# A change to a kernel

A Trainium2 kernel in raw Bass. Each change is traced through the code before it is run; then its result is given, and at the end why.

## The inputs

From the reference program:

~~~python
D_MODEL = 1024
BATCH = 1
SEQ = 512
DEPTH = 1
DEC_BATCH = 8
DEC_SEQ = 4
PAST_LEN = 4096
PAGE_SIZE = 128
H_RET = 4
DK_RET = D_MODEL // H_RET
DV_RET = 2 * DK_RET
D_RET_QK = H_RET * DK_RET
D_RET_V = H_RET * DV_RET
RET_CHUNK = 128
ROPE_BASE = 10000.0
GN_EPS = 1e-5
D_RNN = 1536
RNN_BLOCK = 128
N_RNN_BLOCKS = D_RNN // RNN_BLOCK
CONV_W = 4
LRU_C = 8.0
D_FF = -(-8 * D_MODEL // (3 * 256)) * 256
RMS_EPS = 1e-6
IN_WIDTHS = (D_RET_QK, D_RET_QK, D_RET_V, D_RET_V, D_RNN, D_RNN)
N_IN = sum(IN_WIDTHS)
SPLITS = tuple(int(s) for s in np.cumsum(IN_WIDTHS)[:-1])
kernel_name = "retnet_rglru_parallel_gated_decoder_step"
~~~

The reference program's inputs, by name, type and shape:

~~~text
x_prompt: float32 [1, 512, 1024]
x_sample: float32 [8, 4, 1024]
state_ret: float32 [1, 8, 4, 256, 512]
state_rnn_h: float32 [1, 8, 1536]
state_rnn_conv: float32 [1, 8, 3, 1536]
c_prompt: float32 [1, 1024]
c_sample: float32 [8, 1024]
w_ada: float32 [1, 1024, 6144]
b_ada: float32 [1, 6144]
norm_pre_mix: float32 [1, 1024]
norm_post_mix: float32 [1, 1024]
norm_pre_ffn: float32 [1, 1024]
norm_post_ffn: float32 [1, 1024]
w_in: float32 [1, 1024, 9216]
ret_gn_w: float32 [1, 2048]
w_br_ret: float32 [1, 2048, 1024]
conv_w: float32 [1, 4, 1536]
conv_b: float32 [1, 1536]
w_rg_a: float32 [1, 12, 128, 128]
b_rg_a: float32 [1, 1536]
w_rg_x: float32 [1, 12, 128, 128]
b_rg_x: float32 [1, 1536]
lru_param: float32 [1, 1536]
w_br_rnn: float32 [1, 1536, 1024]
w_mgate: float32 [1, 1024, 2048]
b_mgate: float32 [1, 2048]
w_out: float32 [1, 1024, 1024]
w_ffn_in: float32 [1, 1024, 5632]
w_ffn_out: float32 [1, 2816, 1024]
~~~

## The kernel

This version passes the check below. Parts that the changes do not touch are left out, as marked.

~~~python
from contextlib import ExitStack
import math
import numpy as np
import concourse.bass as bass
from concourse import mybir
ALU = mybir.AluOpType
ACT = mybir.ActivationFunctionType
F32 = mybir.dt.float32
F32R = mybir.dt.float32r
P = 128
D = 1024
KD = D // P
SEQ = 512
NB = 8
TS = 4
NS = NB * TS
T = SEQ + NS
HALF = T // 2
NSEQ = 1 + NB
# ... lines 20 to 25 left out
FF = 2816
NF = FF // P
JT = SEQ // P
ET = DV // P
# ... lines 30 to 40 left out
CON = {}
# ... lines 42 to 47 left out
RAW = 2
# ... lines 49 to 51 left out
RING = 3
AHEAD = 2
COLS = 1024
# ... lines 55 to 57 left out
ADA_COLS = COLS // GROUPS
ROWS = 32
def gamma(h):
    return float(np.float32(1.0) - np.float32(2.0) ** np.float32(-5.0 - h))
class Plan:
    def __init__(self):
        self.slabs = []
        self.slab = {}
        self.tile = {}
        self.place = []
        self.kinds = {}
        self.ringed = []
        self.half_tile = {}
        self.steps = 0
        self.slab_end = {}
        self.tile_end = {}
        self.bank = {}
# ... lines 75 to 80 stand in the diff
        mine = self.kinds.setdefault(kind, [])
        self.place.append((kind, len(mine)))
        mine.append(len(self.slabs))
        if kind != "early":
            self.ringed.append(len(self.slabs))
        self.slabs.append((key, cols))
    def step(self, slab_key, tile_key=None):
        self.steps += 1
        if slab_key is not None:
# ... lines 90 to 97 left out
        for side, key in enumerate(keys):
# ... lines 99 to 104 left out
    def use_bank(self, key, b):
        self.bank[key] = (b, self.uses[b])
        self.uses[b] += 1
    def use_pair(self, key, p):
        self.pair[key] = (p, self.pair_uses[p])
        self.pair_uses[p] += 1
LAST_PARTS = (slice(0, 352), slice(352, T))
# ... lines 112 to 117 stand in the diff
    if h:
        after[("v", 0)].append("mean")
        after[("v", 2)].append("var")
        after.update({("br", 1): ["p0"], ("br", 3): ["sc", "b0"], ("br", 5): ["b1", "p1"], ("br", 7): ["o01", "b2"],
                      ("g", 0): ["b3", "o23", "p2"], ("g", 1): ["fs", "b4"], ("g", 2): ["b5", "p3"],
                      ("g", 3): ["b6", "os", "b7"]})
    else:
        after.update({("g", 0): ["p0", "sc", "b0"], ("g", 1): ["o01", "b1", "p1", "o2", "b2"],
# ... lines 126 to 135 left out
def later_slabs(m, part):
    first = 4 * m + 2 * part
# ... lines 138 to 148 left out
def make_plan():
    pl = Plan()
    ring = [0]
    def bank(key):
        pl.use_bank(key, 4 + ring[0] % 3)
        ring[0] += 1
    def block(b):
# ... lines 156 to 163 left out
        for half in range(2):
            bank(("mu", h, half))
    def var(h):
        for half in range(2):
# ... lines 168 to 212 left out
    for h in range(H):
        after = retention_units(h)
# ... lines 215 to 241 left out
    for name, m, half in held:
        pl.step((name, m, "w", 0), (name, m, half))
    for key in (("post", 0), ("pre2", 0), ("post", 1), ("pre2", 1)):
        bank(key)
    for half in range(2):
        for n in range(EARLY):
# ... lines 248 to 256 stand in the diff
    pl.add_tile(last)
    for i, n in enumerate(FO_PARTS):
        pl.add_slab((*last, "w", i), n * P)
    pl.step(None, (*last, 0))
    for i in range(len(FO_PARTS)):
        pl.step((*last, "w", i), (*last, 1))
    for half in range(2):
        bank(("post2", half))
    return pl
def slab_source(w, key):
# ... lines 267 to 284 left out
    return w["w_fo"][key[1], :, off:off + FO_PARTS[key[3]] * P]
def hybrid_layer_kernel(nc, w, out):
    pl = make_plan()
    def val(table, key):
        at, n = table[key]
        return slice(at, at + n)
    with ExitStack() as top:
        def sem(name):
            return top.enter_context(nc.semaphore(name))
# ... lines 294 to 299 stand in the diff
        w_hi = sb(top, "w_hi", [P, RING, COLS], F32R)
        w_lo = sb(top, "w_lo", [P, RING, COLS], F32R)
        vec = sb(top, "vec", [P, NVEC])
        con = sb(top, "con", [P, NCON])
        mod = sb(top, "mod", [P, 48, NSEQ])
# ... lines 305 to 371 left out
        turning = ExitStack()
        v3 = sb(turning, "v3", [P, ET, 3 * NS])
        k3 = sb(turning, "k3", [P, 2, 3 * NS])
        turning.close()
        f_out = pm[:, 0:2 * DV].rearrange("p (d e) -> p d e", d=2)
# ... lines 377 to 386 stand in the diff
        early_hi = sb(early, "early_hi", [P, 2 * EARLY, COLS], F32R)
        early_raw0 = sb(early, "early_raw0", [P, 4, COLS])
        sb(early, "first_a_lo", [P, (NF + EARLY) * T - EARLY * T - (2 * EARLY + 4) * COLS])
# ... lines 390 to 395 stand in the diff
        ffn.close()
        vec_in, con_in, rg_in = sem("vec_in"), sem("con_in"), sem("rg_in")
        x_loaded = [sem(f"x_loaded{i}") for i in range(4)]
        ada_in = [sem(f"ada_in{i}") for i in range(FIRST_BLOCKS * KD)]
        late_in = [sem(f"late_in{i}") for i in range(ADA_RING)]
        raw_in = [sem(f"raw_in{i}") for i in range(RAW)]
        early_in = [sem(f"early_in{i}") for i in range(2 * EARLY)]
        cosin_in, dec_in, xres_in = sem("cosin_in"), sem("dec_in"), sem("xres_in")
# ... lines 404 to 407 left out
        hi_ready, lo_ready = sem("hi_ready"), sem("lo_ready")
        multiplied = sem("multiplied")
        taken = [sem(f"taken{i}") for i in range(2)]
        bank_full = {b: sem(f"bank_full{b}") for b in (4, 5, 6, 7)}
        bank_free = {b: sem(f"bank_free{b}") for b in (4, 5, 6, 7)}
# ... lines 413 to 422 left out
        mo_ready, half_gated = sem("mo_ready"), sem("half_gated")
        xsq_ready, h_scaled = sem("xsq_ready"), sem("h_scaled")
        modulated, h_hi_ready, h_ready = sem("modulated"), sem("h_hi_ready"), sem("h_ready")
# ... lines 426 to 430 left out
        scanned, last_saved, y_ready = sem("scanned"), sem("last_saved"), sem("y_ready")
        q_ready, k_ready, qc_ready = sem("q_ready"), sem("k_ready"), sem("qc_ready")
        k3_ready, v3_ready = sem("k3_ready"), sem("v3_ready")
        vst_ready, kst_ready = sem("vst_ready"), sem("kst_ready")
# ... lines 435 to 440 stand in the diff
        def ccol(name, i=0, n=None, rows=P):
            a, k = CON[name]
            n = k if n is None else n
            return con[0:rows, a + i:a + i + n]
        def halves(ap):
            return ap.rearrange("p (a c) -> p a c", a=2)
        def out_tile(key):
            p = pl.tile[key] % 2
            return ps[:, 2 * p:2 * p + 2, 0:HALF]
        def out_part(part):
            n = LAST_PARTS[part].stop - LAST_PARTS[part].start
            return ps[:, 2 * (pl.tile[("fo", KD - 1)] % 2) + part, 0:n]
        def out_half(key):
            pair, side = pl.half_tile[key]
# ... lines 455 to 460 stand in the diff
            return slice(half * HALF, HALF if half == 0 else SEQ)
        def parts_of(i):
            kind, n = pl.place[i]
            if kind == "early":
                return early_hi[:, n, :], early_lo[:, n, :], None
            r = pl.ringed.index(i)
            return w_hi[:, r % RING, :], w_lo[:, r % RING, :], pl.ringed[r - RING] if r >= RING else None
        def samples(ap):
            return ap[:, SEQ:T].rearrange("p (b t) -> p b t", t=TS)
        def wait_tile(eng, key):
            eng.wait_ge(multiplied, pl.tile_end[key])
        def took(key):
            return taken[pl.tile[key] % 2], pl.tile[key] // 2 + 1
        def wait_took(eng, key):
            eng.wait_ge(*took(key))
# ... lines 476 to 506 left out
        def scores(j):
            at = sum(SEQ - i * P for i in range(j))
# ... lines 509 to 524 left out
        block = top.enter_context(nc.Block())
        @block.sync
        def _(sp):
            nxt = [0]
            late = [0]
            def load_late(n):
                while late[0] < n:
# ... lines 532 to 534 left out
                    if j >= ADA_RING:
                        sp.wait_ge(late_used, j - ADA_RING + 1)
# ... lines 537 to 539 left out
            def load_to(s):
                while nxt[0] <= s and nxt[0] < len(pl.slabs):
                    i = nxt[0]
                    key, cols = pl.slabs[i]
                    place, loaded, _, last = raw_slab(i)
                    if last is not None:
                        sp.wait_ge(lo_ready, last + 1)
                    sp.dma_start(place[:, 0:cols], slab_source(w, key)).then_inc(loaded, 16)
                    nxt[0] += 1
            def load_x(i):
                sp.dma_start(x_in[:, 2 * i:2 * i + 2, :], w["x"][:, 2 * i:2 * i + 2, :]).then_inc(x_loaded[i], 16)
            sp.dma_start(con[:], w["con"]).then_inc(con_in, 16)
            load_x(0)
            sp.dma_start(vec[:], w["vec"]).then_inc(vec_in, 16)
            for i in range(1, 4):
                load_x(i)
            for n in range(FIRST_BLOCKS * KD):
                if n == KD:
                    load_to(pl.slab[("gr", 0, "w", 0)])
                sp.dma_start(ada_raw[:, n, :], w["w_ada"][n // KD, n % KD]).then_inc(ada_in[n], 16)
            load_to(pl.slab[("gr", 1, "w", 0)])
            sp.wait_ge(h_ready, KD)
            sp.wait_ge(c4_ready, 1)
            sp.dma_start(rg_w[:], w["w_rg"]).then_inc(rg_in, 16)
            def recurrences_done():
                sp.wait_ge(last_saved, NR)
                sp.wait_ge(tails_saved, NR)
                sp.wait_ge(y_ready, NR)
# ... lines 568 to 574 left out
            sp.dma_start(out["rnn"], rnn_out[:]).then_inc(stored, 16)
            load_to(pl.slab[("v", 0, 1, "w", 0)])
            rnn_memory_free(sp)
            sp.dma_start(cosin[:], w["cosin"]).then_inc(cosin_in, 16)
            for h in range(H):
                load_to(pl.slab[("k", h, 0, "w", 0)])
                if h:
                    wait_freed(sp, ("sc", h - 1, JT - 1))
                sp.dma_start(dec[:], w["dec"][h]).then_inc(dec_in, 16)
            load_to(pl.slab[("wo", KD - 2 * EARLY, "w", 0)])
# ... lines 585 to 590 stand in the diff
                for k in range(KD):
                    sp.wait_ge(y_done, KD * half + k + 1)
                    sp.dma_start(out["y"][:, k, cols], xr_[:, k, cols]).then_inc(stored, 16)
            sp.wait_ge(stored, 16 * (1 + 2 * KD))
        @block.tensor
        def _(pe):
# ... lines 597 to 600 left out
            def three_passes(dst, s, wcol, x_hi, x_lo, first, last):
                hi, lo, _ = parts_of(s)
                whi, wlo = hi[:, wcol:wcol + P], lo[:, wcol:wcol + P]
                for j, (a, b) in enumerate(((whi, x_hi), (whi, x_lo), (wlo, x_hi))):
                    for half in range(2):
                        mm = nc.tensor.matmul(dst[:, half, :], a, b[:, half * HALF:(half + 1) * HALF],
                                              start=first and j == 0, stop=last and j == 2)
                return mm
            def part_passes(dst, s, wcol, x_hi, x_lo, cols, first, last):
                hi, lo, _ = parts_of(s)
                whi, wlo = hi[:, wcol:wcol + P], lo[:, wcol:wcol + P]
# ... lines 612 to 619 stand in the diff
                    pe.wait_ge(lo_ready, s + 1)
# ... lines 621 to 626 stand in the diff
                    mm.then_inc(multiplied, 1)
                    if before_last is not None and i == len(parts) - 1:
                        before_last()
                    if after is not None:
                        after[i]()
            def take_bank(key):
                b, u = pl.bank[key]
                if u:
                    pe.wait_ge(bank_free[b], u)
# ... lines 636 to 641 left out
            def modulation(bank, k, slab, last):
                for g in range(GROUPS):
                    mm = nc.tensor.matmul(ps[g * ROWS:(g + 1) * ROWS, bank, 0:ADA_COLS], c_rows[:, k, :],
                                          slab[:, g * ADA_COLS:(g + 1) * ADA_COLS], start=k == 0, stop=k == KD - 1,
                                          skip_group_check=True)
# ... lines 647 to 680 left out
            def first_tiles(name, ks):
                key = (name, 0)
                s = pl.slab[(*key, "w", 0)]
                if ks[0] == 0:
                    claim(key)
                    pe.wait_ge(lo_ready, s + 1)
                for k in ks:
                    pe.wait_ge(h_ready, k + 1)
                    mm = three_passes(out_tile(key), s, k * P, h_hi[:, k, :], h_lo[:, k, :], k == 0, k == KD - 1)
                if ks[-1] == KD - 1:
                    mm.then_inc(multiplied, 1)
# ... lines 692 to 728 left out
            for m in range(KD):
# ... lines 730 to 737 left out
                project(("bn", m), BN_PARTS, y_hi, y_lo, y_ready if m == 0 else None, 0,
                        after=[lambda: modulate(0), lambda: modulate(1)],
                        before_last=(lambda b=b: turn_later(b)) if m and m % 2 == 0 else None)
            turn_later(ADA_BLOCKS - 1)
            def branch(h, m):
# ... lines 743 to 745 left out
                pe.wait_ge(lo_ready, s + 1)
# ... lines 747 to 751 left out
                mm.then_inc(multiplied, 1)
            def total(keys, src, ready, value):
                pe.wait_ge(ready, value)
# ... lines 755 to 798 left out
            def outputs(h, tiles):
# ... lines 800 to 803 left out
                for o in tiles:
                    dst, full = take_bank(("o", h, o))
                    for j in range(JT):
                        mm = nc.tensor.matmul(dst[:, j * P:SEQ], v_tok[:, j, o * P:(o + 1) * P],
                                              scores(j), start=j == 0, stop=j == JT - 1,
                                              skip_group_check=True)
# ... lines 810 to 819 left out
            def cross(h, pair):
# ... lines 821 to 827 left out
                for b in (2 * pair, 2 * pair + 1):
                    u = h * NB + b
                    for d in range(2):
                        g = 2 * (b % 2) + d
                        nc.tensor.matmul(ps[g * NS:(g + 1) * NS, 7, :], q_st[:, d, NS * b:NS * (b + 1)],
                                         state[:, u % STATES, d, :], start=pair == 0, stop=pair == NB // 2 - 1 and g > 0,
                                         skip_group_check=True)
# ... lines 835 to 846 left out
            def within_samples(h):
                wait_freed(pe, ("scs", h))
                wait_freed(pe, ("tvs", h))
                nc.tensor.matmul(ps[0:NS, 7, :], pms[:, :], v_raw[0:NS, :], start=False, stop=True,
                                 skip_group_check=True).then_inc(bank_full[7], 1)
# ... lines 852 to 881 left out
            for h in range(H):
                after = retention_units(h)
# ... lines 884 to 900 left out
            def claim_half(key):
                pair, side = pl.half_tile[key]
                if side == 0:
                    claim(pair)
                pe.wait_ge(lo_ready, pl.slab[(key[0], key[1], "w", 0)] + 1)
# ... lines 906 to 908 left out
            for i, key in enumerate(held_halves()):
# ... lines 910 to 914 left out
                mm.then_inc(multiplied, 1)
            add_squares(0, range(KD))
            total_part(("post", 1), cols_of(1), 2)
            for half in range(2):
                for n in range(EARLY):
# ... lines 920 to 922 left out
                    for k in range(KD):
                        if (half, n, k) == (0, EARLY - 1, 0):
                            add_squares(1, range(0, KD - 2))
                        if (half, n, k) == (0, EARLY - 1, 3):
                            add_squares(1, range(KD - 2, KD))
                        if n == 0:
                            pe.wait_ge(h_ready, KD * (1 + half) + k + 1)
                        for key in both:
# ... lines 931 to 942 stand in the diff
                k = 0
                for i, n in enumerate(FO_PARTS):
                    s = pl.slab[(*last, "w", i)]
                    pe.wait_ge(lo_ready, s + 1)
                    for j in range(n):
                        mm = part_passes(out_part(half), s, j * P, a_hi[:, k, :], a_lo[:, k, :], LAST_PARTS[half], k == 0,
                                         k == NF - 1)
                        k += 1
                    if half or i == len(FO_PARTS) - 1:
                        mm.then_inc(multiplied, 1)
# ... lines 953 to 956 left out
        def _(act):
# ... lines 958 to 961 left out
            def split_to(s):
                while nxt[0] <= s and nxt[0] < len(pl.slabs):
                    i = nxt[0]
                    cols = pl.slabs[i][1]
                    src, loaded, value, _ = raw_slab(i)
                    act.wait_ge(loaded, value)
# ... lines 968 to 973 stand in the diff
                split_to(pl.slab[(*key, "w", part)] + AHEAD)
            def evacuate(key, dst, func=ACT.Copy, **kw):
                wait_tile(act, key)
                do(A(halves(dst), out_tile(key), func, **kw), *took(key), wait=False)
            def hi_of_first(part):
                act.wait_ge(samples_ready, part + 1)
                for k in range(part * KD // 2, (part + 1) * KD // 2):
# ... lines 981 to 985 left out
                    do(A(h_hi[:, k, :], x_in[:, k, :], ACT.Copy), h_hi_ready, wait=False)
# ... lines 987 to 1008 left out
            for b in range(FIRST_BLOCKS):
                act.wait_ge(block_done, KD * (b + 1))
                do(A(ada_row0[:, b, :], ps[:, (2, 7)[b], 0:ADA_COLS], ACT.Copy), row_ready, wait=False)
# ... lines 1012 to 1033 left out
            def modulation_rows(b):
# ... lines 1035 to 1037 left out
                do(A(ada_row[:, :], ps[:, 4, 0:ADA_COLS], ACT.Copy), *pair_freed(("ad", b)), wait=False)
            act.wait_ge(h_ready, KD)
            for n in range(NR):
# ... lines 1041 to 1050 left out
                do(A(xp[:, n % 2, 3:3 + HALF], t[:, 0, :], ACT.Copy), wait=False)
                do(A(xp[:, n % 2, 3 + HALF:3 + SEQ], t[:, 1, 0:SEQ - HALF], ACT.Copy), wait=False)
                do(A(xs[:, n % 2, :, 3:3 + TS], t[:, 1, SEQ - HALF:HALF].rearrange("p (b t) -> p b t", t=TS),
                     ACT.Copy), *took(("xr", n)), wait=False)
# ... lines 1055 to 1079 left out
            def turned(key, dst, src, **kw):
                wait_full(act, key)
                do(A(dst, src, ACT.Copy, **kw), *freed(key), wait=False)
# ... lines 1083 to 1138 left out
            for h in range(H):
                after = retention_units(h)
# ... lines 1141 to 1160 left out
            for m in range(KD):
                split_to(pl.slab[("br", H - 1, m // 2, "w")] + AHEAD)
                act.wait_ge(mixed, m + 1)
                do(A(h_hi[:, m, :], acc[:, m, :], ACT.Copy), mix_hi_ready, wait=False)
            def gated(name, m, gate, added):
                t = out_tile((name, m))
                wait_tile(act, (name, m))
                if added:
                    act.wait_ge(sq_added, added)
                do(A(halves(sqn[:, m % 2, :]), t, ACT.Square), sq_ready, wait=False)
                do(A(mo[:, m, 0:HALF], t[:, 0, :], ACT.Copy, scale=gate[:, m, 0:1]), wait=False)
                do(A(mo[:, m, HALF:SEQ], t[:, 1, 0:SEQ - HALF], ACT.Copy, scale=gate[:, m, 0:1]), wait=False)
                do(A(mo[:, m, SEQ:T], t[:, 1, SEQ - HALF:HALF], ACT.Copy), *took((name, m)), wait=False)
            def gated_half(name, m, half, t, gate, added, read):
                wait_tile(act, (name, m, half))
                act.wait_ge(sq_added, added)
                do(A(sqn[:, m % 2, cols_of(half)], t, ACT.Square), sq_ready, wait=False)
                if half == 0:
                    do(A(mo[:, m, 0:HALF], t, ACT.Copy, scale=gate[:, m, 0:1]), *read, wait=False)
                    return
                do(A(mo[:, m, HALF:SEQ], t[:, 0:SEQ - HALF], ACT.Copy, scale=gate[:, m, 0:1]), wait=False)
                do(A(mo[:, m, SEQ:T], t[:, SEQ - HALF:HALF], ACT.Copy), *read, wait=False)
            def held_tile(m, half):
                key = ("wo", m, half)
                pair, side = pl.half_tile[key]
                read = took(pair) if side else (mo_ready, 1) if (m, half) == (KD - 1, 0) else (None, None)
                n = KD - len(HELD)
                added = (m - 2 if m < n + 2 else n) if half == 0 else m - 2 if m < n + 2 else KD - 1
                gated_half("wo", m, half, out_half(key), gate1, added, read)
            def square_of_sum(half, k):
                act.wait_ge(x1_ready, KD * half + k + 1)
                do(A(x1_sq[:, k, :], xr_[:, k, cols_of(half)], ACT.Square), xsq_ready, wait=False)
            def hi_of_second(half, k):
# ... lines 1194 to 1199 stand in the diff
                    act.wait_ge(a_ready, EARLY * half + n - 1)
                do(A(a_tmp[:, n % 2, cols_of(half)], out_half(("fg", n, half)), ACT.Silu), half_gated, wait=False)
            act.wait_ge(mix_ready, KD)
            states_stored(act)
            for m in range(KD - len(HELD)):
                split_to(pl.slab[("wo", m + 2, "w", 0)])
                gated("wo", m, gate1, max(m - 2, 1) if m >= 2 else 0)
            split_to(pl.slab[("wo", KD - 1, "w", 0)])
# ... lines 1208 to 1210 left out
            split_to(pl.slab[("fu", EARLY - 1, "w", 0)])
            x1 = iter(range(KD))
            for m, n in zip(HELD, (2, 3, 3)):
                held_tile(m, 1)
                for _ in range(n):
                    square_of_sum(0, next(x1))
            std(("pre2",), 0, rsn, D, eps_rms)
            std(("post",), 1, rsn, D, eps_rms)
# ... lines 1219 to 1224 stand in the diff
            silu_half(1, 0)
            for k in range(KD):
                hi_of_second(1, k)
            silu_half(2, 0)
# ... lines 1229 to 1239 stand in the diff
            ahead(("fo", KD - 1), 2)
            last = KD - 1
            for part, cols in enumerate(LAST_PARTS):
                t, end = out_part(part), min(cols.stop, SEQ)
                wait_tile(act, ("fo", last, part))
                act.wait_ge(sq_added, KD + KD - 3)
                do(A(sqn[:, last % 2, cols], t, ACT.Square), sq_ready, wait=False)
                do(A(mo[:, last, cols.start:end], t[:, 0:end - cols.start], ACT.Copy, scale=gate2[:, last, 0:1]),
                   *((None, None) if part else (mo_ready, 2)), wait=False)
# ... lines 1249 to 1253 left out
        def _(dve):
# ... lines 1255 to 1258 left out
            def split_to(s):
                while nxt[0] <= s and nxt[0] < len(pl.slabs):
                    i = nxt[0]
                    cols = pl.slabs[i][1]
                    dve.wait_ge(hi_ready, i + 1)
                    hi, lo, _ = parts_of(i)
                    V.tensor_tensor(lo[:, 0:cols], raw_slab(i)[0][:, 0:cols], hi[:, 0:cols].bitcast(F32),
                                    ALU.subtract).then_inc(lo_ready, 1)
                    nxt[0] += 1
            def ahead(key, part=0):
                split_to(pl.slab[(*key, "w", part)] + AHEAD)
# ... lines 1270 to 1276 left out
            def lo_of_input(first, x, k):
                dve.wait_ge(h_hi_ready, first + k + 1)
# ... lines 1279 to 1294 left out
            def add_bias(tile, src, g, n):
                per = ADA_COLS // P
                bias = vcol("b_ada", tile, per * n).rearrange("p (g j) -> p g j", j=per)
                parts = src[:, 0:ADA_COLS].rearrange("p (j g c) -> p g j c", j=per, c=ROWS)
# ... lines 1299 to 1304 left out
            def first_input(part):
                ks = slice(part * KD // 2, (part + 1) * KD // 2)
                dve.wait_ge(turned0, part + 1)
# ... lines 1308 to 1392 left out
            def rope(name, h, i):
# ... lines 1394 to 1400 left out
                else:
                    do(V.tensor_tensor(halves(rot[:, 0, :]), x, sin, ALU.mult), wait=False)
                    do(V.tensor_tensor(halves(rot[:, 1, :]), x, cos, ALU.mult), *took((name, h, 1)))
                    do(V.tensor_tensor(dst[:, 0, :], dst[:, 0, :], rot[:, 0, :], ALU.subtract), wait=False)
# ... lines 1405 to 1419 left out
            def add_tiles(h):
                wait_full(dve, ("os", h))
                parts = ps[:, pl.bank[("os", h)][0], :].rearrange("p (e g c) -> p e c g", e=ET, c=NS)
# ... lines 1423 to 1455 left out
            def mix_last(m):
# ... lines 1457 to 1461 left out
                do(V.tensor_tensor(acc[:, m, :], acc[:, m, :], ga, ALU.add), mixed, wait=False)
# ... lines 1463 to 1500 left out
            for h in range(H):
                after = retention_units(h)
# ... lines 1503 to 1547 left out
            def add_to_norm(ready, m, cols, signal):
                dve.wait_ge(sq_ready, KD + ready)
# ... lines 1550 to 1560 left out
            def add_normed(half, k, signal):
                y, x, r = (t[:, prompt_of(half)] for t in (mo[:, k, :], xr_[:, k, :], rsn))
                do(V.tensor_tensor(y, y, r, ALU.mult))
                do(V.tensor_tensor(x, x, y, ALU.add), signal, wait=False)
# ... lines 1565 to 1569 left out
            def second_input(half):
                at = prompt_of(half)
# ... lines 1572 to 1579 left out
            def product_half(n, half):
                key = ("fu", n, half)
                t = a_tmp[:, n % 2, cols_of(half)]
                dve.wait_ge(half_gated, EARLY * half + n + 1)
# ... lines 1584 to 1594 left out
            dve.wait_ge(xres_in, 16)
# ... lines 1596 to 1613 left out
            hs2 = mo[:, :, SEQ:T]
            do(V.tensor_tensor(hs2, xr_[:, :, SEQ:T], rsn[:, SEQ:T].unsqueeze(1).to_broadcast([P, KD, NS]), ALU.mult))
            do(V.tensor_tensor(all_samples(mo), all_samples(mo), for_samples(scale2), ALU.mult))
            do(V.tensor_tensor(all_samples(mo), all_samples(mo), for_samples(mod[:, 3 * KD:4 * KD, :]), ALU.add))
            do(V.tensor_copy(h_hi[:, :, SEQ:T], hs2))
            do(V.tensor_tensor(h_lo[:, :, SEQ:T], hs2, h_hi[:, :, SEQ:T].bitcast(F32), ALU.subtract))
            second_input(1)
            product_half(2, 0)
# ... lines 1622 to 1635 stand in the diff
                if m:
                    add_to_norm(first + m + 1, m, whole, sq_added)
            ahead(("fo", KD - 1), 2)
            def add_last(part, k):
                at = slice(LAST_PARTS[part].start, min(LAST_PARTS[part].stop, SEQ))
                y, x, r = mo[:, k, at], xr_[:, k, at], rsn[:, at]
                do(V.tensor_tensor(y, y, r, ALU.mult))
                do(V.tensor_tensor(x, x, y, ALU.add), y_done, wait=False)
            def one_over_last(part):
                wait_freed(dve, ("post2", part))
                r = rsn[:, LAST_PARTS[part]]
                do(V.reciprocal(r, r))
# ... lines 1648 to 1653 stand in the diff
                    add_to_norm(first + KD + 1, KD - 1, LAST_PARTS[1], norm_summed)
            wait_took(dve, ("fo", KD - 1))
            one_over_last(1)
            samples_normed(gate2)
            for k in range(KD):
                add_last(1, k)
        @block.gpsimd
        def _(pool):
# ... lines 1662 to 1677 left out
            pool.wait_ge(h_ready, KD)
# ... lines 1679 to 1716 left out
            for h in range(H):
# ... lines 1718 to 1729 left out
                for b in range(NB):
# ... lines 1731 to 1737 left out
                    lo = slice(2 * NS, 3 * NS)
                    do(G.tensor_tensor(k_st[lo, u % 2, :], k_msk[lo, :], k_st[lo, u % 2, :].bitcast(F32),
                                       ALU.subtract), kst_ready)
                    if STATES <= u + 2 < H * NB:
                        last = u + 2 - STATES
                        pool.wait_ge(s_stored[last % STATES], 16 * (last // STATES + 1))
                        load_state(u + 2)
                    if u:
# ... lines 1746 to 1751 stand in the diff
        at, n = CON[name]
        con[0:rows, at:at + n] = np.asarray(a, np.float64).reshape(rows, n)
    lg = [math.log(gamma(h)) for h in range(H)]
    put("ident", P, np.eye(P))
# ... lines 1756 to 1773 left out
    kk, mm = w.shape
    return w.reshape(kk // P, P, mm // P, P).transpose(2, 1, 0, 3).reshape(mm // P, P, kk)
def kernel(**inputs):
# ... lines 1777 to 1779 left out
    at = {}
# ... lines 1781 to 1785 left out
    parts = {
# ... lines 1787 to 1810 left out
    at["w_fin"] = np.stack([weight_tiles(x["w_ffn_in"][0][:, :FF]), weight_tiles(x["w_ffn_in"][0][:, FF:])], axis=1)
# ... lines 1812 to 1835 left out
~~~

## The check

Each version is built for the chip and then run in the instruction-level simulator with its race detector on. The run must end, and the outputs must be finite and agree with the reference within bounds. A version can fail by a data race, a semaphore race, a deadlock, NaN or inf, wrong values, a read of memory that it has not written, or a refusal by the build. The simulator fills memory that was never written with NaN and refuses most reads of bytes that still belong to an earlier tile.

## Change 1, to the kernel above

~~~diff
--- before.py
+++ after.py
@@ -75,6 +75,7 @@
         self.uses = [0] * 8
         self.pair = {}
         self.pair_uses = [0] * 4
+        self.banks_before = []
     def add_slab(self, key, cols):
         self.slab[key] = len(self.slabs)
         kind = "early" if key[0] in ("fg", "fu") and key[1] < EARLY else "raw"
@@ -112,6 +113,10 @@
 HELD = tuple(range(KD - RING, KD))
 EARLY = 3
 FO_PARTS = (8, 7, 7)
+FIRST = 6
+PAIRS = NF - FIRST
+PRODUCTS = 7
+BLOCK = KD // 2 * P
 def retention_units(h):
     after = {("v", 0): [], ("v", 1): ["tv0"], ("v", 2): ["tv1"], ("v", 3): ["tv2"], ("k", 0): ["tv3", "tvs"],
              ("q", 0): ["tk"]}
@@ -248,9 +253,10 @@
             pl.add_halves([("fg", n, half), ("fu", n, half)])
             for name in ("fg", "fu"):
                 pl.step((name, n, "w", 0), (name, n, half))
-    for n in range(EARLY, NF):
+    for n in range(EARLY, FIRST):
         pl.whole(("fg", n), 1, [KD])
         pl.whole(("fu", n), 1, [KD])
+    pl.banks_before = list(pl.uses)
     for m in range(KD - 1):
         pl.whole(("fo", m), 3, FO_PARTS)
     last = ("fo", KD - 1)
@@ -294,6 +300,9 @@
         def sb(ctx, name, shape, dt=F32):
             return ctx.enter_context(nc.sbuf_tensor(name, shape, dt))
         ps = top.enter_context(nc.psum_tensor("ps", [P, 8, 512], F32))
+        h_scope = ExitStack()
+        h_mem = sb(h_scope, "h_mem", [P, 2, KD, T])
+        h_scope.close()
         h_hi = sb(top, "h_hi", [P, KD, T], F32R)
         h_lo = sb(top, "h_lo", [P, KD, T], F32R)
         raw = sb(top, "raw", [P, RAW, COLS])
@@ -377,10 +386,15 @@
         ret.close()
         gbr_scope.close()
         ffn = ExitStack()
-        mo = sb(ffn, "mo", [P, KD, T])
-        xr_ = sb(ffn, "x_res", [P, KD, T])
-        sqn = sb(ffn, "sqn", [P, 2, T])
-        rsn = sb(ffn, "rsn", [P, T])
+        norm = ExitStack()
+        mo = sb(norm, "mo", [P, KD, T])
+        xr_ = sb(norm, "x_res", [P, KD, T])
+        sqn = sb(norm, "sqn", [P, 2, T])
+        rsn = sb(norm, "rsn", [P, T])
+        norm.close()
+        x_lo = sb(ffn, "x_lo", [P, KD, T], F32R)
+        x_hi = sb(ffn, "x_hi", [P, KD, T], F32R)
+        s13_raw = sb(ffn, "s13_raw", [P, 2, 2, BLOCK])
         a_tmp = sb(ffn, "a_tmp", [P, 2, T])
         early = ExitStack()
         sb(early, "first_a_hi", [P, EARLY * T])
@@ -390,6 +404,11 @@
         early_lo = sb(early, "early_lo", [P, 2 * EARLY, COLS], F32R)
         early_raw1 = sb(early, "early_raw1", [P, 2, COLS])
         early.close()
+        a_scope = ExitStack()
+        a_mem = sb(a_scope, "a_mem", [P, 2, NF, T])
+        a_scope.close()
+        s24_raw = a_mem[:, :, NF - 1, 0:BLOCK]
+        a22_raw = a_mem[:, 1, NF - 2, 0:BLOCK]
         x1_sq = early_raw0[:, 0:3, :].rearrange("p s c -> p (s c)")[:, 0:KD * HALF].rearrange("p (k t) -> p k t", k=KD)
         a_hi = sb(ffn, "a_hi", [P, NF, T], F32R)
         a_lo = sb(ffn, "a_lo", [P, NF, T], F32R)
@@ -435,6 +454,15 @@
         r_ready = sem("r_ready")
         mixed, mix_hi_ready, mix_ready, x1_ready = (sem(n) for n in ("mixed", "mix_hi_ready", "mix_ready", "x1_ready"))
         a_ready, y_done = sem("a_ready"), sem("y_done")
+        a11_in = [sem(f"a11_in{i}") for i in range(2)]
+        s1_in = [sem(f"s1_in{i}") for i in range(2)]
+        s3_in = [sem(f"s3_in{i}") for i in range(2)]
+        a22_in = sem("a22_in")
+        x1_stored, h_kept, x_summed, x_hi_ready, x_ready = (sem(n) for n in ("x1_stored", "h_kept", "x_summed",
+                                                                            "x_hi_ready", "x_ready"))
+        sums_ready, blocks_hi, blocks_ready = sem("sums_ready"), sem("blocks_hi"), sem("blocks_ready")
+        product_done, part_copied, row_made, pair_gated, banks_read, a_hi_ready = (sem(n) for n in (
+            "product_done", "part_copied", "row_made", "pair_gated", "banks_read", "a_hi_ready"))
         def vcol(name, i, n=1):
             a = VEC[name][0] + i
             return vec[:, a:a + n]
@@ -455,6 +483,43 @@
             return ps[:, 2 * (pl.tile[pair] % 2) + side, 0:HALF]
         def took_half(key):
             return took(pl.half_tile[key][0])
+        last_plain = pl.slab[("fu", FIRST - 1, "w", 0)]
+        def place_of(slab):
+            return (pl.ringed.index(last_plain) + slab - 1) % RING
+        def blocks_to(w, h, slab):
+            if slab == 3:
+                return h[:, 0:2, HALF:HALF + BLOCK // 2]
+            return w[:, place_of(slab), :].rearrange("p (b c) -> p b c", b=2)
+        def blocks_from(p, slab):
+            if slab == 3:
+                return a22_raw.rearrange("p (b c) -> p b c", b=2)
+            if slab == 2:
+                return s24_raw
+            if slab == 1:
+                return s13_raw[:, p % 2, :, :]
+            return raw[:, p % 2, :].rearrange("p (b c) -> p b c", b=2)
+        def block_columns(w, h, name, k):
+            if name == "A22":
+                at = HALF + k % 2 * P
+                return h[:, k // 2, at:at + P]
+            slab, side = {"A11": (0, 0), "A12": (0, 1), "S1": (1, 0), "S3": (1, 1), "S2": (2, 0), "S4": (2, 1)}[name]
+            at = side * BLOCK + k * P
+            return w[:, place_of(slab), at:at + P]
+        def x_block(h, x, name):
+            src, part, half = {"B11": (h, 0, 0), "B21": (h, 1, 0), "B22": (h, 1, 1), "XC": (x, 0, 0), "XB": (x, 0, 1),
+                               "XA": (x, 1, 1), "XD": (x, 1, 0)}[name]
+            return src[:, part * KD // 2:(part + 1) * KD // 2, half * HALF:(half + 1) * HALF]
+        def copied(i):
+            return h_mem[:, i // 2, 2 + i % 2, HALF:T]
+        def product_banks(p):
+            if p % 2:
+                return 4, 5, 6
+            first, second = (2 * (pl.tile[(name, FIRST - 1)] % 2) for name in ("fg", "fu"))
+            return first, first + 1, second
+        def products_until(p, n):
+            return PRODUCTS * p + n
+        def a_count(n):
+            return 2 * EARLY + max(n - EARLY + 1, 0)
         def cols_of(half):
             return slice(half * HALF, (half + 1) * HALF)
         def prompt_of(half):
@@ -585,6 +650,36 @@
             sp.wait_ge(mix_ready, KD)
             states_stored(sp)
             sp.dma_start(xr_[:], w["x"]).then_inc(xres_in, 16)
+            load_to(pl.slab[("fu", EARLY, "w", 0)])
+            sp.wait_ge(x1_ready, 2 * KD)
+            sp.dma_start(out["y"], xr_[:]).then_inc(x1_stored, 16)
+            load_to(last_plain)
+            def load_blocks(p):
+                n, u = FIRST + p, p % 2
+                if p < 2:
+                    of_slot = [i for i in pl.kinds["raw"] if i <= last_plain and pl.place[i][1] % RAW == u]
+                    sp.wait_ge(lo_ready, of_slot[-1] + 1)
+                else:
+                    sp.wait_ge(blocks_ready, 4 * (p - 2) + 1)
+                sp.dma_start(raw[:, u, :], w["w_fin"][n, 0]).then_inc(a11_in[u], 16)
+                if p < 2:
+                    sp.wait_ge(h_ready, 3 * KD)
+                else:
+                    sp.wait_ge(blocks_ready, 4 * (p - 2) + 2)
+                sp.dma_start(s13_raw[:, u, 0, :], w["w_fin"][n, 1][:, 0:BLOCK]).then_inc(s1_in[u], 16)
+                sp.dma_start(s13_raw[:, u, 1, :], w["w_fin"][n, 1][:, 0:BLOCK]).then_inc(s3_in[u], 16)
+                if p:
+                    sp.wait_ge(blocks_ready, 4 * (p - 1) + 4)
+                sp.dma_start(a22_raw, w["w_fin"][n, 1][:, BLOCK:2 * BLOCK]).then_inc(a22_in, 16)
+            for p in range(PAIRS):
+                load_blocks(p)
+            for i in range(RAW):
+                of_set = [p for p in range(PAIRS) if p % 2 == pl.place[last_plain + 1 + i][1] % RAW]
+                sp.wait_ge(blocks_ready, 4 * of_set[-1] + 1)
+                load_to(last_plain + 1 + i)
+            sp.wait_ge(product_done, products_until(PAIRS, 0))
+            sp.wait_ge(x1_stored, 16)
+            sp.dma_start(xr_[:], out["y"]).then_inc(xres_in, 16)
             load_to(len(pl.slabs) - 1)
             for half in range(2):
                 cols = LAST_PARTS[half]
@@ -612,8 +707,10 @@
                 for j, (a, b) in enumerate(((whi, x_hi), (whi, x_lo), (wlo, x_hi))):
                     mm = nc.tensor.matmul(dst, a, b[:, cols], start=first and j == 0, stop=last and j == 2)
                 return mm
-            def project(key, parts, hi, lo, ready=None, base=0, after=None, before_last=None):
+            def project(key, parts, hi, lo, ready=None, base=0, after=None, before_last=None, each=None):
                 claim(key)
+                if key == ("fo", 0):
+                    pe.wait_ge(banks_read, PAIRS - 1)
                 k, total = 0, sum(parts)
                 for i, n in enumerate(parts):
                     s = pl.slab[(*key, "w", i)]
@@ -621,6 +718,8 @@
                     for j in range(n):
                         if ready is not None:
                             pe.wait_ge(ready, base + k + 1)
+                        if each is not None:
+                            each(k)
                         mm = three_passes(out_tile(key), s, j * P, hi[:, k, :], lo[:, k, :],
                                           k == 0, k == total - 1)
                         k += 1
@@ -931,12 +1030,49 @@
                             mm = half_step(key, k)
                             if k == KD - 1:
                                 mm.then_inc(multiplied, 1)
-            for n in range(EARLY, NF):
+            for n in range(EARLY, FIRST):
                 project(("fg", n), [KD], h_hi, h_lo)
                 project(("fu", n), [KD], h_hi, h_lo)
-            pe.wait_ge(a_ready, 2 * EARLY + NF - EARLY)
+            def product(bank, block, name, add=False):
+                for k in range(KD // 2):
+                    whi, wlo = (block_columns(w, h, block, k) for w, h in ((w_hi, h_hi), (w_lo, h_lo)))
+                    xh, xl = x_block(h_hi, x_hi, name)[:, k, :], x_block(h_lo, x_lo, name)[:, k, :]
+                    for j, (a, b) in enumerate(((whi, xh), (whi, xl), (wlo, xh))):
+                        mm = nc.tensor.matmul(ps[:, bank, 0:HALF], a, b, start=not add and k == 0 and j == 0,
+                                              stop=k == KD // 2 - 1 and j == 2, skip_group_check=True)
+                mm.then_inc(product_done, 1)
+            for p in range(PAIRS):
+                q, s, t = product_banks(p)
+                if p == 0:
+                    wait_took(pe, ("fg", FIRST - 1))
+                if p == 1:
+                    for b in (q, s, t):
+                        pe.wait_ge(bank_free[b], pl.banks_before[b])
+                if p >= 2:
+                    pe.wait_ge(banks_read, p - 1)
+                pe.wait_ge(blocks_ready, 4 * p + 1)
+                product(q, "A11", "B11")
+                if p == 0:
+                    wait_took(pe, ("fu", FIRST - 1))
+                    pe.wait_ge(x_ready, 1)
+                pe.wait_ge(blocks_ready, 4 * p + 2)
+                product(t, "S1", "XC")
+                if p == 0:
+                    pe.wait_ge(x_ready, 4)
+                pe.wait_ge(blocks_ready, 4 * p + 3)
+                pe.wait_ge(part_copied, 4 * p + 1)
+                product(q, "S2", "XA", add=True)
+                product(s, "A12", "B21")
+                pe.wait_ge(part_copied, 4 * p + 3)
+                product(q, "S3", "XB", add=True)
+                product(t, "S4", "B22", add=True)
+                pe.wait_ge(blocks_ready, 4 * p + 4)
+                pe.wait_ge(part_copied, 4 * p + 4)
+                product(q, "A22", "XD", add=True)
+            def a_there(k):
+                pe.wait_ge(a_ready, a_count(k))
             for m in range(KD - 1):
-                project(("fo", m), FO_PARTS, a_hi, a_lo)
+                project(("fo", m), FO_PARTS, a_hi, a_lo, each=a_there if m == 0 else None)
             last = ("fo", KD - 1)
             claim(last)
             for half in range(2):
@@ -968,6 +1104,8 @@
                     hi, _, last = parts_of(i)
                     if last is not None:
                         act.wait_ge(multiplied, pl.slab_end[last])
+                    if last_plain < i <= last_plain + RING:
+                        act.wait_ge(product_done, products_until(PAIRS - 1, 4 + i - last_plain - 1))
                     A(hi[:, 0:cols], src[:, 0:cols], ACT.Copy).then_inc(hi_ready, 1)
                     nxt[0] += 1
             def ahead(key, part=0):
@@ -1194,6 +1332,11 @@
                 act.wait_ge(h_scaled, KD * half + k + 1)
                 do(A(h_hi[:, k, prompt_of(half)], mo[:, k, prompt_of(half)], ACT.Identity, bias=mod[:, 3 * KD + k, 0:1]),
                    h_hi_ready, wait=False)
+            def keep(half):
+                at = prompt_of(half)
+                for k in range(KD):
+                    act.wait_ge(h_ready, KD * (1 + half) + k + 1)
+                    do(A(mo[:, k, at], mo[:, k, at], ACT.Identity, bias=mod[:, 3 * KD + k, 0:1]), h_kept, wait=False)
             def silu_half(n, half):
                 wait_tile(act, ("fg", n, half))
                 if n >= 2:
@@ -1219,6 +1362,7 @@
             for k in range(KD):
                 hi_of_second(0, k)
             silu_half(0, 0)
+            keep(0)
             for k in range(KD):
                 square_of_sum(1, k)
             std(("pre2",), 1, rsn, D, eps_rms)
@@ -1229,11 +1373,70 @@
             ahead(("fg", EARLY))
             for n in range(EARLY):
                 silu_half(n, 1)
-            for n in range(EARLY, NF):
-                ahead(("fg", n))
+            keep(1)
+            def plain_ahead(key):
+                split_to(min(pl.slab[(*key, "w", 0)] + AHEAD, last_plain))
+            def hi_of_blocks(p, slab):
+                if p == PAIRS:
+                    split_to(last_plain + 1 + slab)
+                    return
+                u, loaded = p % 2, 16 * (p // 2 + 1)
+                if slab == 0:
+                    act.wait_ge(a11_in[u], loaded)
+                elif slab == 1:
+                    act.wait_ge(s1_in[u], 2 * loaded)
+                    act.wait_ge(s3_in[u], 2 * loaded)
+                elif slab == 2:
+                    act.wait_ge(sums_ready, p + 1)
+                else:
+                    act.wait_ge(a22_in, 16 * (p + 1))
+                if p:
+                    act.wait_ge(product_done, products_until(p - 1, 4 + slab))
+                else:
+                    act.wait_ge(multiplied, pl.tile_end[(("fu", FIRST - 2), ("fg", FIRST - 1), ("fu", FIRST - 1),
+                                                         ("fu", FIRST - 1))[slab]])
+                do(A(blocks_to(w_hi, h_hi, slab), blocks_from(p, slab), ACT.Copy), blocks_hi, wait=False)
+            def copy_part(p, i, product):
+                act.wait_ge(product_done, products_until(p, product))
+                if p:
+                    act.wait_ge(row_made, 3 * (p - 1) + (1, 2, 3, 2)[i])
+                q, _, t = product_banks(p)
+                do(A(copied(i), ps[:, t if i == 1 else q, 0:HALF], ACT.Copy), part_copied, wait=False)
+            def gate_pair(p):
+                act.wait_ge(row_made, 3 * p + 3)
+                do(A(a_tmp[:, 0, :], a_tmp[:, 0, :], ACT.Silu), half_gated, wait=False)
+            def hi_of_gated(p):
+                act.wait_ge(pair_gated, p + 1)
+                do(A(a_hi[:, FIRST + p, :], a_tmp[:, 0, :], ACT.Copy), a_hi_ready, wait=False)
+            act.wait_ge(x1_stored, 16)
+            for i, name in enumerate(("XC", "XB", "XA", "XD")):
+                act.wait_ge(x_summed, i + 1)
+                do(A(x_block(None, x_hi, name), x_block(None, mo, name), ACT.Copy), x_hi_ready, wait=False)
+            for n in range(EARLY, FIRST):
+                plain_ahead(("fg", n))
                 act.wait_ge(a_ready, EARLY + n - 1 if n >= EARLY + 2 else n + 2)
                 evacuate(("fg", n), a_tmp[:, n % 2, :], ACT.Silu)
-                ahead(("fu", n))
+                plain_ahead(("fu", n))
+                if n == FIRST - 1:
+                    hi_of_blocks(0, 0)
+                    hi_of_blocks(0, 1)
+            for p in range(PAIRS):
+                if p < 1:
+                    hi_of_blocks(p, 2)
+                if p:
+                    gate_pair(p - 1)
+                hi_of_blocks(p, 3)
+                copy_part(p, 0, 1)
+                if p:
+                    hi_of_gated(p - 1)
+                copy_part(p, 1, 2)
+                copy_part(p, 2, 3)
+                hi_of_blocks(p + 1, 0)
+                copy_part(p, 3, 5)
+                hi_of_blocks(p + 1, 1)
+                hi_of_blocks(p + 1, 2)
+            gate_pair(PAIRS - 1)
+            hi_of_gated(PAIRS - 1)
             for m in range(KD - 1):
                 ahead(("fo", m), 2)
                 gated("fo", m, gate2, KD + max(m - 2, 1) if m >= 2 else 0)
@@ -1622,14 +1825,89 @@
             ahead(("fg", EARLY))
             for n in range(EARLY):
                 product_half(n, 1)
-            for n in range(EARLY, NF):
-                ahead(("fg", n))
-                ahead(("fu", n))
+            def plain_ahead(key):
+                split_to(min(pl.slab[(*key, "w", 0)] + AHEAD, last_plain))
+            def sums_of_input():
+                dve.wait_ge(h_kept, 2 * KD)
+                b11, b12 = (x_block(None, mo, name) for name in ("XC", "XB"))
+                b21, b22 = (x_block(None, mo, name) for name in ("XD", "XA"))
+                do(V.tensor_tensor(b11, b11, b12, ALU.subtract), x_summed)
+                do(V.tensor_tensor(b12, b22, b12, ALU.subtract), x_summed)
+                do(V.scalar_tensor_tensor(b22, b11, -1.0, b22, ALU.mult, ALU.subtract), x_summed)
+                do(V.scalar_tensor_tensor(b21, b22, -1.0, b21, ALU.mult, ALU.subtract), x_summed)
+                for i, name in enumerate(("XC", "XB", "XA", "XD")):
+                    dve.wait_ge(x_hi_ready, i + 1)
+                    do(V.tensor_tensor(x_block(None, x_lo, name), x_block(None, mo, name),
+                                       x_block(None, x_hi, name).bitcast(F32), ALU.subtract), x_ready)
+            def sums_of_weights(p):
+                u, loaded = p % 2, 16 * (p // 2 + 1)
+                a11, a12 = raw[:, u, 0:BLOCK], raw[:, u, BLOCK:2 * BLOCK]
+                s2, s4 = s24_raw[:, 0, :], s24_raw[:, 1, :]
+                dve.wait_ge(a11_in[u], loaded)
+                dve.wait_ge(s1_in[u], 2 * loaded)
+                do(V.tensor_tensor(s2, s13_raw[:, u, 0, :], a11, ALU.add))
+                do(V.tensor_tensor(s4, s2, a12, ALU.add), sums_ready)
+            def lo_of_blocks(p, slab):
+                if p == PAIRS:
+                    split_to(last_plain + 1 + slab)
+                    return
+                dve.wait_ge(blocks_hi, 4 * p + slab + 1)
+                do(V.tensor_tensor(blocks_to(w_lo, h_lo, slab), blocks_from(p, slab),
+                                   blocks_to(w_hi, h_hi, slab).bitcast(F32), ALU.subtract), blocks_ready)
+            gate, up = a_tmp[:, 0, :], a_tmp[:, 1, :]
+            def first_row(p, half):
+                _, s, t = product_banks(p)
+                dve.wait_ge(part_copied, 4 * p + (1, 3)[half])
+                dve.wait_ge(product_done, products_until(p, (4, 6)[half]))
+                do(V.tensor_tensor(gate[:, cols_of(half)], copied((0, 2)[half]), ps[:, (s, t)[half], 0:HALF], ALU.add),
+                   row_made)
+            def second_row(p):
+                dve.wait_ge(part_copied, 4 * p + 4)
+                do(V.tensor_tensor(up[:, cols_of(1)], copied(3), copied(1), ALU.add), row_made)
+            def gated_pair(p):
+                dve.wait_ge(half_gated, 2 * EARLY + p + 1)
+                dve.wait_ge(product_done, products_until(p, 7))
+                for half in range(2):
+                    g = gate[:, cols_of(half)]
+                    u = up[:, cols_of(1)] if half else ps[:, product_banks(p)[0], 0:HALF]
+                    do(V.scalar_tensor_tensor(g, u, -1.0, g, ALU.mult, ALU.mult), pair_gated if half else banks_read)
+            def lo_of_gated(p):
+                dve.wait_ge(a_hi_ready, p + 1)
+                do(V.tensor_tensor(a_lo[:, FIRST + p, :], gate, a_hi[:, FIRST + p, :].bitcast(F32), ALU.subtract), a_ready)
+            def plain_gated(n):
                 t = a_tmp[:, n % 2, :]
                 wait_took(dve, ("fg", n))
                 wait_tile(dve, ("fu", n))
                 do(V.tensor_tensor(halves(t), halves(t), out_tile(("fu", n)), ALU.mult), *took(("fu", n)))
                 split_x(a_hi[:, n, :], a_lo[:, n, :], t, a_ready)
+            for n in range(EARLY, FIRST):
+                plain_ahead(("fg", n))
+                plain_ahead(("fu", n))
+                if n == EARLY:
+                    sums_of_input()
+                if n < FIRST - 1:
+                    plain_gated(n)
+            sums_of_weights(0)
+            lo_of_blocks(0, 0)
+            lo_of_blocks(0, 1)
+            for p in range(PAIRS):
+                lo_of_blocks(p, 2)
+                if p:
+                    gated_pair(p - 1)
+                else:
+                    plain_gated(FIRST - 1)
+                lo_of_blocks(p, 3)
+                if p:
+                    lo_of_gated(p - 1)
+                if p + 1 < PAIRS:
+                    sums_of_weights(p + 1)
+                first_row(p, 0)
+                lo_of_blocks(p + 1, 0)
+                second_row(p)
+                lo_of_blocks(p + 1, 1)
+                first_row(p, 1)
+            gated_pair(PAIRS - 1)
+            lo_of_gated(PAIRS - 1)
             first = len(items)
             for m in range(KD - 1):
                 ahead(("fo", m), 2)
@@ -1648,6 +1926,7 @@
             add_to_norm(first + KD, KD - 1, LAST_PARTS[0], norm_summed)
             dve.wait_ge(mo_ready, 2)
             one_over_last(0)
+            dve.wait_ge(xres_in, 32)
             for k in range(KD):
                 add_last(0, k)
                 if k == KD // 2 - 1:
@@ -1746,6 +2025,12 @@
                         store_state(u - 1)
             store_state(H * NB - 1)
             states_stored(pool)
+            for p in range(PAIRS):
+                n, u = FIRST + p, p % 2
+                for i, (added, loaded) in enumerate(((w["w_fin"][n, 1][:, BLOCK:2 * BLOCK], s1_in[u]),
+                                                     (w["w_fin"][n, 0][:, 0:BLOCK], s3_in[u]))):
+                    pool.wait_ge(loaded, 32 * (p // 2) + 16)
+                    pool.dma_start(s13_raw[:, u, i, :], added, accum_op=ALU.add).then_inc(loaded, 16)
 def constants():
     con = np.zeros((P, NCON), np.float32)
     def put(name, rows, a):
~~~

### Trace

1. Hunks in order.
- Plan: `banks_before`, filled after the bank keys and tiles up to `FIRST`.
- Constants: FIRST=6, NF=22, PAIRS=16, PRODUCTS=7, BLOCK=512.
- `h_mem`, a probe allocation [P,2,KD,T] closed before `h_hi` and `h_lo`, hence an alias of them.
- mo, xr_, sqn, rsn now in `norm`, closed; x_lo, x_hi (F32R) and s13_raw start at the same address.
- `a_mem` aliases a_hi/a_lo; s24_raw is row 21 of both; a22_raw is row 20 of a_lo.
- New semaphores and helpers.
- SP: stores xr_ to out["y"], block loads, reload of xr_.
- PE: `each`, product loop of 7 products per pair.
- ACT: keep, hi_of_blocks, copy_part, gate_pair, hi_of_gated.
- DVE: sums, lo_of_blocks, rows, gating.
- Pool: accumulating DMAs into s13_raw.

2. Algebra. Weights W=[[A11,A12],[A21,A22]], where row 1 is gate (w_fin[n,0]) and row 2 is up (w_fin[n,1]). BLOCK=512 is the first half of K. In raw slot u, columns 0:512 are A11 and 512:1024 are A12. s13_raw slot 0 is A21 plus Pool's A22: S1=A21+A22. Slot 1 is A21 plus A11. S2 = S1 + A11 and S4 = S2 + A12. All are sums, so A11 must be stored with a sign convention.

3. Input sums, in `sums_of_input`. XC=B11-B12, at the b11 place. b12 place: XB = B22-B12. b22 place: -(XC)-B22 = B12-B11-B22 = XA. b21 place: -XA-B21 = B11+B22-B12-B21 = XD. x_block maps B21 to (part 1, half 0) and B22 to (1,1), as XD and XA do. Consistent.

4. Product results. PE on q: A11·B11, copied(0). On t: S1·XC, copied(1). q += S2·XA, copied(2) (product 3). s: A12·B21 (product 4). q += S3·XB, product 5, copied(3). t += S4·B22, product 6. q += A22·XD, product 7.
Gate half 0 = copied(0)+s = A11B11+A12B21. Correct.
Gate half 1 = copied(2)+t = A11B11 + S2·XA + S1·XC + S4·B22. Coefficients: B11: A11 - S2 + S1 = 0. B12: S2 - S1 = A11. B22: -S2+S4 = A12. So A11B12+A12B22. Correct.

5. Up row. copied(3)=A11B11+S2·XA+S3·XB, with S3=A21+A11. Up half 1 = copied(3)+copied(1): B11: A11-S2+S1=0. B12: S2-S3-S1 = A11-A21-A11 = -A21. B22: -S2+S3 = -A22. This is the negative, and `gated_pair` multiplies by -1.0. Up half 0 = q after product 7: B11: A11-S2+A22=-A21. B12: S2-S3-A22 = 0. B22: -S2+S3+A22 = 0. B21: -A22. Negative again. The algebra closes.

6. Is copied(1) from t before S4? `copy_part(p,1,2)` waits product 2, and the PE waits part_copied 4p+3 before the t accumulate. Product 3 (q) waits 4p+1, product 5 waits 4p+3, product 7 waits 4p+4. Each accumulate runs after the copy that reads its bank. Does start clear matter? q opens with start at A11, t at S1, s at A12, each in its own bank, so bits persist and the add is onto matmul data.

7. Banks. Odd p: 4,5,6. Even p: pair of fg5 is (first, first+1), and second is one bank of the other pair. fg5 and fu5 are consecutive tiles, so the pairs differ. p=0 waits took fg5, where ACT's Silu evacuated, and took fu5 before t. `s` = first+1 is covered by the fg5 wait. p=1 waits bank_free up to banks_before. Bank 4-6 uses at that point are the ones before post2; post2 is added later. `mo` and bank 7 are untouched. p≥2 waits banks_read ≥ p-1: gated_pair(p-2) has read q of p-2. Reads of s,t by first_row precede it on DVE, and copies of p-2 are chained. Correct.
For ("fo",0): claim waits for took of tile two earlier, fg5, and banks_read 15 = pair 14's. Pair 15 uses 4..6. fo 1 needs only fu5's pair, also free by then. post2 uses bank ring 4-6: the PE writing it after sq_ready of fo tiles; pair 15 gated, since fo(0) waits a_ready for all k. Covered.

8. a_there counts: a_count(k)=6+max(k-2,0); k=21 gives 25. a_ready increments: 6 halves, 3 plain (if split_x signals once), 16 pairs = 25. k=3 gives 7. Right.
But ordering: DVE plain_gated(5) comes in loop p=0, still before lo_of_gated(0).

9. Weight slots. last_plain at ringed index R; place_of(slab)=(R+slab-1)%3: slab 0 → R-1 (fg5), slab 1 → R (fu5), slab 2 → R+1≡R-2 (fu4). hi_of_blocks(0,0) waits tile_end of fu4! The slot of slab 0 is (R-1)%3, last used by ringed R-1 = fg5. The waits list: slab 0: ("fu",4), 1: ("fg",5), 2: ("fu",5). Hence slab 0 should be at slot R-2. The order of slots needs to be held against the reuse waits, so the next step does that with R as a number.

10. `parts_of` gives slot r % 3 with r the index in `ringed`. Each of fg, fu adds one slab, so with R = index of fu5: fu4 is R-2, fg5 is R-1, fu5 is R. Take R%3=0: fu4 in slot 1, fg5 in slot 2, fu5 in slot 0. `place_of` returns (R + slab - 1) % 3: slab 0 → 2, slab 1 → 0, slab 2 → 1. So slab 0 goes over fg5, slab 1 over fu5, slab 2 over fu4. The waits in `hi_of_blocks` at p=0 are tile_end of fu4, fg5, fu5 for slabs 0, 1, 2. They belong to slots 1, 2, 0, a rotation by one.

11. Does another wait hide this? Slab 0: `hi_of_blocks(0, 0)` follows `evacuate(("fg", 5))`, whose `wait_tile` covers fg5, so slot 2 is free. Slab 1: ACT waits s1_in, s3_in at 32 and tile_end of fg5, then writes `w_hi[:, 0, :]`. The PE is then in `project(("fu", 5))`, with 8 k steps of three_passes reading that slot. The loads behind s1_in need `h_ready` 3*KD and, for raw, lo_ready of plain slabs (split before fu5's matmuls). Pool's accumulates need those loads only. `x_summed` and `x1_stored` come from earlier work. Nothing there waits for fu5's last matmul. The queue order on ACT says nothing about the PE.

12. DVE has the same hole: `lo_of_blocks(0, 1)` waits blocks_hi 2 and writes `w_lo` slot 0. `plain_gated(FIRST - 1)`, which holds the fu5 wait, comes later in the p=0 loop. So both w_hi and w_lo of fu5 are overwritten unordered with the PE's reads.

13. The tail. At p+1 == PAIRS, `split_to(last_plain + 1)` writes ringed R+1, slot 1, after product 4 of pair 15. Slot 1 holds slab 2 (S2, S4), and S4 is read by product 6. ACT's guard `4 + i - last_plain - 1` = 4 does not reach it. Conversely `blocks_ready` does not help. This is a second overlap, and it would also spoil values. In the middle (p=7 to 8) the slots are the same for both pairs, and waits 4, 5, 6 match last uses A12, S3, S4; those trips are clean.

14. Slab 3: h[:, 0:2, 272:528] is in B12, unread by any product and free after fu5; its p=0 wait is fu5. copied(i) at rows 2,3, columns 272:544 of both parts: copy_part(0,0) follows hi_of_blocks(0,3), so fu5 is done. Clean.

15. s13_raw: the Pool accumulate waits the base load's 16 and then adds its own 16, which makes 32 per two-pair turn; the base reload waits blocks_ready of slab 1 two pairs back. `sums_of_weights` reading slot 0 waits 2*loaded, and its read precedes lo_of_blocks(p,1) on DVE. Accumulating DMA is on Pool, as the Trainium skill requires on the DMA page.

16. Pool, SP and DVE waits form no cycle at p=0: a11_in needs lo_ready of the plain slabs, split before `sums_of_weights(0)`. No build rule is broken by the new operands: scalar_tensor_tensor has one PSUM tensor at most.

17. Weighing: the algebra, banks and counts hold. The slot rotation leaves slab 1 of pair 0 written by ACT and DVE while fu5's matmuls may read it, and the fo slab later written over S4. A race detector should meet the unordered w_hi access first; wrong values would be the secondary effect. The forecast is a data race in the weight ring.

Verdict before the run: it fails with a data race (chance of passing: 4 in 100).

### Result

The version deadlocked.

~~~text
DeadlockException: Deadlock detected!
simulate(): machine quiescent with 14 timeline(s) still parked — deadlock:
  Core 0: DVE waits for ACT, ACT waits for DVE.
  Core 0: DVE is stuck at I-15083 (TensorTensor, kernel.py:1468): hi_ready (Sem158) is 137 and must be >= 138. ACT I-12621 (Activation, kernel.py:1109) would add 1, but comes 7 instructions after I-12609, where ACT is stuck; 26 more instructions would add to it.
  Core 0: ACT is stuck at I-12609 (Activation, kernel.py:1414): x_summed (Sem240) is 0 and must be >= 1. DVE I-15085 (Ten
~~~

## Trying a fix

DVE sits in `split_to`, with hi_ready at 137 and 138 needed; ACT sits at `act.wait_ge(x_summed, i + 1)`, with 0 of 1. The message is cut inside DVE I-15085. On DVE, `plain_ahead(("fu", n))` for n = 3 needs the high half of fu4. ACT splits that slab only after its new x_summed loop, while DVE calls `sums_of_input` only after `plain_ahead`. The sums can therefore precede the DVE loop; they need only `keep`, already issued on ACT. A second fault is mended too: `slab - 1` in `place_of` gives the slots of fg5, fu5, fu4, but the p = 0 waits and the tail guards 4, 5, 6 belong to fu4, fg5, fu5. `slab + 1` restores that order for every pair.

~~~diff
--- before.py
+++ after.py
@@ -486,5 +486,5 @@
         last_plain = pl.slab[("fu", FIRST - 1, "w", 0)]
         def place_of(slab):
-            return (pl.ringed.index(last_plain) + slab - 1) % RING
+            return (pl.ringed.index(last_plain) + slab + 1) % RING
         def blocks_to(w, h, slab):
             if slab == 3:
@@ -1881,9 +1881,8 @@
                 do(V.tensor_tensor(halves(t), halves(t), out_tile(("fu", n)), ALU.mult), *took(("fu", n)))
                 split_x(a_hi[:, n, :], a_lo[:, n, :], t, a_ready)
+            sums_of_input()
             for n in range(EARLY, FIRST):
                 plain_ahead(("fg", n))
                 plain_ahead(("fu", n))
-                if n == EARLY:
-                    sums_of_input()
                 if n < FIRST - 1:
                     plain_gated(n)
~~~

DVE now needs only h_kept and x_hi_ready before it asks for fu4, and ACT gets x_summed in turn, so the cycle opens. With `slab + 1`, each block slab enters the slot that its wait freed, and the first three output slabs follow A12, S3 and S4. Counts and memory stay as they were. The remaining risk is a race or a numerical miss in the product loop, which the run never reached, or a conflict in left-out lines. Chance of passing: 80 in 100.

The patched version stopped with an error in the simulator.

~~~text
RuntimeError: Attempt to update semaphore #233 s1_in0 in software dma but it must start at 0 and instead its value is 16
~~~

### A second try, on top of the first

The first try stands: the deadlock is gone, and a fault it hid now shows. The simulator refuses a software DMA's update of s1_in0, which must start at 0 but holds 16. `load_blocks` has SP add 16 to `s1_in[u]` for the base load, and the change's new Pool loop then gives the same semaphore to its accumulating DMA. `s3_in[u]` has the same slip, in both slots. The Trainium skill's DMA page likewise asks that a semaphore be 0 at its first DMA use. Base loads and accumulates need separate semaphores. Four suffice without a new one: per slot, `s13_in` counts both SP loads and `s13_added` both Pool accumulates. Each turn adds 32 to each, and every wait asks for the full 32 * (turn + 1).

~~~diff
--- before.py
+++ after.py
@@ -456,6 +456,6 @@
         a_ready, y_done = sem("a_ready"), sem("y_done")
         a11_in = [sem(f"a11_in{i}") for i in range(2)]
-        s1_in = [sem(f"s1_in{i}") for i in range(2)]
-        s3_in = [sem(f"s3_in{i}") for i in range(2)]
+        s13_in = [sem(f"s13_in{i}") for i in range(2)]
+        s13_added = [sem(f"s13_added{i}") for i in range(2)]
         a22_in = sem("a22_in")
         x1_stored, h_kept, x_summed, x_hi_ready, x_ready = (sem(n) for n in ("x1_stored", "h_kept", "x_summed",
@@ -667,6 +667,6 @@
                 else:
                     sp.wait_ge(blocks_ready, 4 * (p - 2) + 2)
-                sp.dma_start(s13_raw[:, u, 0, :], w["w_fin"][n, 1][:, 0:BLOCK]).then_inc(s1_in[u], 16)
-                sp.dma_start(s13_raw[:, u, 1, :], w["w_fin"][n, 1][:, 0:BLOCK]).then_inc(s3_in[u], 16)
+                sp.dma_start(s13_raw[:, u, 0, :], w["w_fin"][n, 1][:, 0:BLOCK]).then_inc(s13_in[u], 16)
+                sp.dma_start(s13_raw[:, u, 1, :], w["w_fin"][n, 1][:, 0:BLOCK]).then_inc(s13_in[u], 16)
                 if p:
                     sp.wait_ge(blocks_ready, 4 * (p - 1) + 4)
@@ -1385,6 +1385,5 @@
                     act.wait_ge(a11_in[u], loaded)
                 elif slab == 1:
-                    act.wait_ge(s1_in[u], 2 * loaded)
-                    act.wait_ge(s3_in[u], 2 * loaded)
+                    act.wait_ge(s13_added[u], 2 * loaded)
                 elif slab == 2:
                     act.wait_ge(sums_ready, p + 1)
@@ -1845,5 +1844,5 @@
                 s2, s4 = s24_raw[:, 0, :], s24_raw[:, 1, :]
                 dve.wait_ge(a11_in[u], loaded)
-                dve.wait_ge(s1_in[u], 2 * loaded)
+                dve.wait_ge(s13_added[u], 2 * loaded)
                 do(V.tensor_tensor(s2, s13_raw[:, u, 0, :], a11, ALU.add))
                 do(V.tensor_tensor(s4, s2, a12, ALU.add), sums_ready)
@@ -2027,8 +2026,7 @@
             for p in range(PAIRS):
                 n, u = FIRST + p, p % 2
-                for i, (added, loaded) in enumerate(((w["w_fin"][n, 1][:, BLOCK:2 * BLOCK], s1_in[u]),
-                                                     (w["w_fin"][n, 0][:, 0:BLOCK], s3_in[u]))):
-                    pool.wait_ge(loaded, 32 * (p // 2) + 16)
-                    pool.dma_start(s13_raw[:, u, i, :], added, accum_op=ALU.add).then_inc(loaded, 16)
+                pool.wait_ge(s13_in[u], 32 * (p // 2 + 1))
+                for i, added in enumerate((w["w_fin"][n, 1][:, BLOCK:2 * BLOCK], w["w_fin"][n, 0][:, 0:BLOCK])):
+                    pool.dma_start(s13_raw[:, u, i, :], added, accum_op=ALU.add).then_inc(s13_added[u], 16)
 def constants():
     con = np.zeros((P, NCON), np.float32)
~~~

Only Pool's software DMAs now raise `s13_added`, which starts at 0, and only SP raises `s13_in`. ACT and DVE wait for 32 more per turn, which both accumulates together supply, and SP reloads a slot only after blocks_ready. The number of semaphores and the memory are unchanged. The product loop has still not run to its end, so a race, a wrong count or a numerical miss behind this stop is the remaining risk. Chance of passing: 80 in 100.

The patched version passed the check.

The runs confirm that the deadlock and the semaphore refusal are cured; the patched version was not run on a chip. The `place_of` hunk was never tested alone. The four sums need only `keep`, but the low halves that `sums_of_input` then writes also wait for `x_hi_ready`. The shared semaphores give up some overlap: S1's accumulate waits for both base loads, and DVE's S2 and S4 wait for S3's accumulate. Separate `s1_added` and `s3_added`, with `s1_in` and `s3_in` kept for the base loads alone, would keep it.

## Why change 1 failed

The rule comes from the code and the message: a wait cannot be met by an instruction that is queued behind a wait whose own increment stands later in the first waiter's queue. Before the change, ACT's split of the next slab stood behind no wait on DVE's input sums, so the look-ahead on DVE was safe. A chip would hang too, since the Trainium skill's page on debugging hangs names unsatisfiable semaphore waits as a cause.

The fault behind the simulator's refusal has its own rule. A software DMA wants a completion semaphore that stands at zero when it first updates it, so one that still holds what a hardware-queue load has added cannot serve it, even where the sums of the counts are right.

The trace in hindsight. Step 16 looked too narrowly. It cleared only Pool, SP and DVE at p=0, by way of `a11_in`, and left out ACT and the handshake over the input sums. Step 11 assumed that "`x_summed` and `x1_stored` come from earlier work", although `sums_of_input()` stood behind DVE's look-ahead. Counting `AHEAD = 2` from fg3 and from fu3 would have shown it.

Step 15 added up the 16s on `s1_in` and `s3_in` rightly, but did not ask which kind of DMA raised each semaphore first. The run of the first try stopped there.

Step 2's remark that A11 needs a sign convention is unsupported. Step 5 places the sign in the `-1.0` factor. Step 7's aside that `mo` is untouched is false, because `keep` and `sums_of_input` write it; the bank argument does not rest on it.

Steps 9 to 13 named a fault that reading supports, in `place_of`. The first run stopped before reaching it, and the first try mended it before any run could show it. The patched version lacks it. Step 17 ranked it first because the certain deadlock had been missed, so its forecast that the race detector would stop the run was false.

To carry over. When a change adds a handshake between two engines that already wait for each other, write both queues side by side, here from the last finished slab. For each wait that stands before an increment the other engine needs, check that its own increment does not stand behind the other engine's wait. Then list, for each new DMA semaphore, which queues raise it, and give software DMAs one of their own.
